# A change to a kernel

A Trainium2 kernel in raw Bass. Each change is traced through the code before it is run; then its result is given, and at the end why.

## The inputs

From the reference program:

~~~python
D_MODEL = 1024
BATCH = 1
SEQ = 128
DEPTH = 2
DEC_BATCH = 1
DEC_SEQ = 512
PAST_LEN = 128
GRID_W = 64
HEAD_DIM = 64
MIX_WIDTH = D_MODEL
GROUP_WIDTH = MIX_WIDTH // 4
N_HEADS_A = GROUP_WIDTH // HEAD_DIM
KV_HEADS_A = 2
Q_PER_KV = N_HEADS_A // KV_HEADS_A
N_HEADS_C = GROUP_WIDTH // HEAD_DIM
N_FOURIER_GROUPS = GROUP_WIDTH // HEAD_DIM
FOURIER_GROUP_DIM = HEAD_DIM
SHORT_CONV = 3
DELTA_CHUNK = 64
Q_BLOCK = 128
ROPE_THETA = 10000.0
D_FF = 2816
N_MOD = 9
EPS = 1e-6
SPLIT_SIZES = (N_HEADS_A * HEAD_DIM, KV_HEADS_A * HEAD_DIM, KV_HEADS_A * HEAD_DIM,
               GROUP_WIDTH, GROUP_WIDTH, GROUP_WIDTH,
               GROUP_WIDTH, GROUP_WIDTH, GROUP_WIDTH, GROUP_WIDTH,
               N_HEADS_C, N_HEADS_C, N_HEADS_C, N_HEADS_C,
               GROUP_WIDTH)
PROJ_WIDTH = sum(SPLIT_SIZES)
kernel_name = 'hybrid_diffusion_parallel_groups_step'
~~~

The reference program's inputs, by name, type and shape:

~~~text
x_prompt: float32 [1, 128, 1024]
x_sample: float32 [1, 512, 1024]
c: float32 [1, 1024]
cache_k: float32 [1, 2, 2, 128, 64]
cache_v: float32 [1, 2, 2, 128, 64]
state_delta: float32 [1, 2, 2, 4, 64, 64]
c_ctx: float32 [1024]
mod_w: float32 [2, 1024, 9216]
mod_b: float32 [2, 9216]
norm_ffn1: float32 [2, 1024]
norm_mix: float32 [2, 1024]
norm_ffn2: float32 [2, 1024]
ffn1_w1: float32 [2, 1024, 2816]
ffn1_w3: float32 [2, 1024, 2816]
ffn1_w2: float32 [2, 2816, 1024]
ffn2_w1: float32 [2, 1024, 2816]
ffn2_w3: float32 [2, 1024, 2816]
ffn2_w2: float32 [2, 2816, 1024]
w_in: float32 [2, 1024, 2576]
w_out: float32 [2, 1024, 1024]
q_norm: float32 [2, 64]
k_norm: float32 [2, 64]
conv_b_w: float32 [2, 3, 256]
conv_c_w: float32 [2, 3, 768]
delta_a_log: float32 [2, 2, 4]
delta_dt_bias: float32 [2, 2, 4]
delta_norm: float32 [2, 64]
final_norm: float32 [1024]
~~~

## The kernel

This version passes the check below. Parts that the changes do not touch are left out, as marked.

~~~python
from contextlib import ExitStack
import concourse.bass as bass
from concourse import mybir
F32 = mybir.dt.float32
F32R = mybir.dt.float32r
ALU = mybir.AluOpType
ACT = mybir.ActivationFunctionType
AX = mybir.AxisListType
P = 128
D = 1024
KC = D // P
DEPTH = 2
CTX, LAT = 128, 512
T = CTX + LAT
NT = T // P
FF = 2816
HEAD = 64
# ... lines 18 to 21 left out
BLK = 256
# ... lines 23 to 31 left out
C_QA, C_KA, C_VA, C_GB, C_GC, C_XB, C_QC, C_KC, C_VC, C_ZC, C_XD = 0, 2, 3, 4, 6, 8, 10, 12, 14, 16, 18
# ... lines 33 to 43 left out
T_TRI = T_NEG + 256
T_SUM = T_TRI + 256
T_BC = T_SUM + 98
T_ROT = T_BC + 7 * 128
T_IDC = T_ROT + 128
T_ALL = T_IDC + CELL
U_COS, U_SIN, U_DFT, U_CL, U_SL, U_CC, U_SCX = 0, 512, 1024, 1280, 1280 + 2048, 1280 + 4096, 1280 + 4096 + 128
# ... lines 51 to 64 left out
    def __init__(self, sem, per_layer, credit=0):
        self.sem, self.per_layer, self.credit = sem, per_layer, credit
    def at(self, layer, n):
        return layer * self.per_layer + (n + self.credit)
def build(nc, a, tables, mixer_tables, outs):
    with ExitStack() as ctx:
        ps_all = ctx.enter_context(nc.psum_tensor("ps", [P, 4096], F32))
        place = [((int(nc.sbuf_base) + 63) // 64) * 64]
        made = {}
        def at(name, cols, dt=F32, offset=None):
            off = place[0] if offset is None else offset
            t = nc.alloc_sbuf_tensor_at(name, [P, cols], dt, offset=off)
            if offset is None:
                place[0] = off + (cols * 4 + 31) // 32 * 32
            made[name] = off
            return t
        xT = at("xT", KC * T)[:].rearrange("p (c t) -> p c t", c=KC)
        hh = at("hh", KC * T, F32R)[:].rearrange("p (c t) -> p c t", c=KC)
        hl = at("hl", KC * T, F32R)[:].rearrange("p (c t) -> p c t", c=KC)
# ... lines 84 to 87 left out
        PT = PTt[:].rearrange("p (c t) -> p c t", c=21)
# ... lines 89 to 91 left out
        PS = PT[:, 20, :]
        tb = at("tb", T_ALL)[:]
# ... lines 94 to 101 left out
        ast = at("ast", 16)[:]
        gsm = at("gsm", 400)[:]
        adt = at("adt", 4)[:]
# ... lines 105 to 112 left out
        rrow = cv
        xcs = at("xcs", 5 * 256, F32, made["hh"] + 4 * T * 4)[:].rearrange("p (t n) -> p t n", t=5)
        kall = ar("kall", A0 + 1280, T)
        vtok = ar("vtok", A0 + 1920, 6 * 128).rearrange("p (t n) -> p t n", t=6)
        pexp = [ar(f"pexp{b}", (A0 + 2688, U_CL)[b], 2 * T).rearrange("p (g t) -> p g t", g=2) for b in range(2)]
        pTs = [ar(f"pTs{g}", (A0 + 3968, U_CL + 2 * T)[g], T).rearrange("p (k n) -> p k n", k=5) for g in range(2)]
# ... lines 119 to 142 left out
        def half(b):
            return slice(CELL * b, CELL * b + CELL)
        def delta_tiles(i):
            return (slice(0, P), slice(0, P)) if i == 0 else (slice(i * P, (i + 1) * P), slice((NT - i) * P, (NT - i + 1) * P))
        oC = PT[:, 0:2, :]
# ... lines 148 to 154 stand in the diff
        rt = PT[:, 10, :]
        ssum = PT[:, 20, :]
        t1 = PT[:, 8:10, :]
        mraw = [PTt[:, 12 * T + 2048 * m:12 * T + 2048 * (m + 1)].rearrange("p (k n) -> p k n", k=KC) for m in range(2)]
        mrow = PTt[:, 12 * T + 4096:12 * T + 5120].rearrange("p (m n) -> p m n", m=2)
# ... lines 160 to 166 stand in the diff
        mask = lambda d, lv: tcol(T_MASK + (d * LEVELS + lv) * CELL, CELL)
        idc = tcol(T_IDC, CELL)
        negm = lambda d: tcol(T_NEG + 128 * d)
        tri = lambda d: tcol(T_TRI + 128 * d)
        def bank(b, n=512, at=0):
            return ps_all[:, b * 512 + at:b * 512 + at + n]
        def pair(q):
            return ps_all[:, q * 1024 + 192:q * 1024 + 832]
        def cells(b, at, n=1):
# ... lines 176 to 179 left out
        def tiles5(b):
            return ps_all[:, b * 512 + 384:b * 512 + 1024].rearrange("p (t n) -> p t n", t=5)
# ... lines 182 to 185 left out
        def ev(name, per_layer, credit=0):
            return Event(S(name), per_layer, credit)
# ... lines 188 to 194 left out
        tables_in, masks_in, out_done, st_in = S("tables_in"), S("masks_in"), S("out_done"), S("st_in")
# ... lines 196 to 207 left out
        mt_in, dft_in, ft_in = ev("mt_in", 16 * 5), ev("dft_in", 16), ev("ft_in", 16)
        cv_ready, cv_used = ev("cv_ready", 6), ev("cv_used", 6)
        ob_ready, ob_hi = ev("ob_ready", 1), ev("ob_hi", 1)
        sq7_ready, nr_done, nq_ready, nrow_ready = (ev(n, 2) for n in ("sq7_ready", "nr_done", "nq_ready", "nrow_ready"))
        bc_done, bc_used = ev("bc_done", 9), ev("bc_used", 9)
        tr_done, tr_used, rot_done, roped = ev("tr_done", 1), ev("tr_used", 1), ev("rot_done", 3), ev("roped", 1)
        nmax_ready, p_exp, p_ready, pT_done, pT_used = (ev(n, 20) for n in ("nmax_ready", "p_exp", "p_ready", "pT_done", "pT_used"))
        s_done, pv_done, pv_used = ev("s_done", 10), ev("pv_done", 10), ev("pv_used", 10)
        f1_done, f1_used, f2_done, f_hi, f_lo = (ev(n, 2) for n in ("f1_done", "f1_used", "f2_done", "f_hi", "f_lo"))
# ... lines 217 to 223 stand in the diff
            ("y", LEVELS), ("ye", YE_TILE), ("p1", LEVELS - 1), ("kb", 1),
            ("wt", 2), ("wte", 2), ("vn", 1), ("vne", 1), ("os", 1), ("ose", 1))) for d in range(2)]
        st_out = ev("st_out", 16 * 4)
        oc_ready, oc_gate, oc_hi, oc_lo = ev("oc_ready", 1), ev("oc_gate", 1), ev("oc_hi", 1), ev("oc_lo", 1)
        kv_out = ev("kv_out", 32)
# ... lines 229 to 242 left out
        def settle(eng):
            eng.sem_inc(settled, 1)
        def raw_count(l, s, use, extra=0):
# ... lines 246 to 251 left out
        def _(sp):
            sp.dma_start(tb[:, 0:T_HEAD], tables[:, 0:T_HEAD]).then_inc(tables_in, 16)
# ... lines 254 to 281 left out
            for l in range(DEPTH):
# ... lines 283 to 299 left out
                for j in range(4):
# ... lines 301 to 303 left out
                    cols = wout[:, j * BLK:(j + 1) * BLK]
# ... lines 305 to 326 left out
        def _(pool):
# ... lines 328 to 342 left out
            def vectors(l):
# ... lines 344 to 350 left out
                for v, name in ((V_QN, "q_norm"), (V_KN, "k_norm"), (V_DN, "delta_norm")):
                    for g in range(2):
                        pool.dma_start(lrow[l][v:v + 1, g * HEAD:(g + 1) * HEAD], a[name][l:l + 1]).then_inc(vec_in[l], 16)
# ... lines 354 to 369 left out
            for l in range(DEPTH):
# ... lines 371 to 374 left out
                settle(pool)
                for lo, hi, there in ((U_DFT, U_CL, dft_in), (U_CL, U_ALL, ft_in), (0, U_DFT, mt_in)):
                    pool.dma_start(ub[:, lo:hi], mixer_tables[:, lo:hi]).then_inc(there.sem, 16)
# ... lines 378 to 383 stand in the diff
                pool.dma_start(vtok[:, 0, :].rearrange("p (h n) -> p h n", h=2),
                               a["cache_v"][0, one].rearrange("o h t n -> (o t) h n")).then_inc(mt_in.sem, 16)
                pool.wait_ge(tr_used.sem, tr_used.at(l, 1))
                settle(pool)
                pool.dma_start(outs[2][0, one].rearrange("o h t n -> (o t) h n"),
                               kct.rearrange("p (h n) -> p h n", h=2)).then_inc(kv_out.sem, 16)
                pool.dma_start(outs[3][0, one].rearrange("o h t n -> (o t) h n"),
                               vtok[:, 5, :].rearrange("p (h n) -> p h n", h=2)).then_inc(kv_out.sem, 16)
# ... lines 392 to 399 left out
                pool.drain().then_inc(oz_ready.sem, 1)
                pool.wait_ge(oz_ready.sem, oz_ready.at(l, 1))
                settle(pool)
                for c in range(2):
                    for g in range(2):
                        pool.dma_start(Slat[64 * g:64 * g + 64, :, c, 64 * g:64 * g + 64],
                                       a["state_delta"][0, one, :, 2 * c + g].rearrange("o d k v -> (o k) d v")).then_inc(st_in, 16)
# ... lines 407 to 429 left out
        def _(pe):
            def fp32(out, lhsT, rhs, start=True, stop=True, loose=False):
                return pe.matmul(out, lhsT, rhs, start=start, stop=stop, skip_group_check=loose)
# ... lines 433 to 560 left out
            for l in range(DEPTH):
# ... lines 562 to 585 left out
                def head_norm_rows(k, chunks):
                    pe.wait_ge(sq7_ready.sem, sq7_ready.at(l, k + 1))
                    for lo, hi in HALVES:
                        for c in range(chunks):
                            mm = fp32(pair(0)[0:14, lo:hi], tb[:, T_SUM + 14 * c:T_SUM + 14 * c + 14],
                                      (sq7 if k == 0 else PT[:, 4:6, :])[:, c, lo:hi], c == 0, c == chunks - 1)
                    mm.then_inc(nr_done.sem, 1)
                def head_norm_spread(k, chunks):
                    pe.wait_ge(nrow_ready.sem, nrow_ready.at(l, k + 1))
                    for c in range(chunks):
                        n = 7 * k + c
                        if c >= 2:
                            pe.wait_ge(bc_used.sem, bc_used.at(l, n - 1))
                        for lo, hi in HALVES:
                            mm = fp32(pair(c % 2)[:, lo:hi], tb[0:14, T_BC + 128 * c:T_BC + 128 * c + 128],
                                      rrow[0:14, 0, lo:hi] if k == 0 else PT[0:14, 8, lo:hi])
                        mm.then_inc(bc_done.sem, 1)
                def fourier_features(c):
                    if c:
                        pe.wait_ge(f_lo.sem, f_lo.at(l, c))
                    for t in range(NT):
                        mm = fp32(ps_all[:, 2816 + t * 256:2816 + (t + 1) * 256], PT[:, C_XD + c, t * P:(t + 1) * P], ub[:, U_DFT:U_DFT + 256])
                    mm.then_inc(f1_done.sem, 1)
                def fourier_tokens(c):
                    pe.wait_ge(f1_used.sem, f1_used.at(l, c + 1))
                    fp32(bank(4, 128, 384), xcs[:, 0, 0:128], ub[:, U_CC:U_CC + 128], True, False)
                    fp32(bank(4, 128, 384), xcs[:, 0, 128:256], ub[:, U_SCX:U_SCX + 128], False, True)
                    for t in range(1, NT):
                        for g in range(2):
                            u0 = (U_CL, U_SL)[g] + (t - 1) * 512
                            mm = fp32(bank(5), xcs[:, t, g * 128:(g + 1) * 128], ub[:, u0:u0 + 512], t == 1 and g == 0, t == NT - 1 and g == 1)
                    mm.then_inc(f2_done.sem, 1)
                pe.wait_ge(masks_in, 16)
                pe.wait_ge(proj_done.sem, proj_done.at(l, 1))
                if l + 1 < DEPTH:
                    pe.wait_ge(vec_in[l + 1], 16 * 12)
# ... lines 622 to 633 stand in the diff
                    pe.transpose(bank(0, 128, (t - 1) * 128), PT[:, C_VA, t * P:(t + 1) * P], ident)
                pe.transpose(bank(1, 128, 0), PT[:, C_VA, 0:P], ident)
# ... lines 636 to 643 stand in the diff
                    n, c = j // 2, j % 2
                    if j:
                        pe.wait_ge(p_exp.sem, p_exp.at(l, 2 * j))
                    for lo, hi in HALVES if n else ((0, P),):
                        for g in range(2):
                            r = half(g)
                            mm = fp32(pair(g)[:, lo:hi], PT[r, C_QA + c, n * P:(n + 1) * P],
                                      kall[r, lo:hi] if n else PT[r, C_KA, lo:hi])
# ... lines 652 to 658 stand in the diff
                    mm.then_inc(pT_done.sem, 1)
                def values(j):
                    keys = range(5) if j >= 2 else (0,)
# ... lines 662 to 704 stand in the diff
                    for h, g in QUADS:
                        r = half(g)
                        mm = fp32(cell(b, at, h, r), lhsT[r, h, :], rhs(r, h))
                    return mm
                def broadcasts(i, d):
                    e, cols, z = dv[d], delta_tiles(i)[d], next_bank(i, d)
                    if i and d == 1:
                        pe.wait_ge(dv[0]["lt"].sem, dv[0]["lt"].at(l, i + 1))
                    elif i:
# ... lines 714 to 725 stand in the diff
                    pe.wait_ge(e["diff"].sem, e["diff"].at(l, i + 1))
                    pe.wait_ge(e["staged"].sem, e["staged"].at(l, i + 1))
                    for h in range(4):
                        g, c = 64 * (h % 2), h // 2
                        kT = PT[g:g + 64, C_KC + c, cols]
                        fp32(bank(z + h % 2, P, c * P), kT, PT[g:g + 64, C_QC + c, cols])
                        mm = fp32(bank(z + h % 2, P, 256 + c * P), kT, b["kbT"][g:g + 64, c, :])
                    mm.then_inc(e["gram"].sem, 1)
# ... lines 734 to 800 left out
                def state_out(i):
                    St = Slat if i else Sctx
                    for d in range(2):
# ... lines 804 to 810 left out
                                     False, True, loose=True)
# ... lines 812 to 822 stand in the diff
                        first_turn(i + 1)
# ... lines 824 to 870 left out
        def _(act):
# ... lines 872 to 884 left out
            def norm(l, st):
                for c in range(KC):
                    act.wait_ge(t1_ready.sem, t1_ready.at(l, 8 * st + c + 1))
                    for s, lo, hi in STREAMS:
                        mm = act.activation(hh[:, c, lo:hi], t1[:, c % 2, lo:hi], ACT.Identity,
                                            bias=mods[l][:, 24 * st + c, s:s + 1])
# ... lines 891 to 895 left out
            def feed_forward(l, f, ahead=None):
# ... lines 897 to 905 left out
                def chunk(i, c, more, q=0, mod=False):
# ... lines 907 to 968 left out
            for l in range(DEPTH):
# ... lines 970 to 987 left out
                act.copy(PS[0:64, :], pair(2)[0:64, :]).then_inc(acc_used.sem, 1)
                act.drain().then_inc(acc_used.sem, 1)
                act.drain().then_inc(proj_done.sem, 1)
                def fourier_features(c):
                    act.wait_ge(f1_done.sem, f1_done.at(l, c + 1))
                    if c:
                        act.wait_ge(f2_done.sem, f2_done.at(l, c))
                    act.copy(xcs, ps_all[:, 2816:4096].rearrange("p (t n) -> p t n", t=5)).then_inc(f1_used.sem, 1)
                def fourier_tokens(c):
                    act.wait_ge(f2_done.sem, f2_done.at(l, c + 1))
                    act.copy(hh[:, 6 + c, :].rearrange("p (t n) -> p t n", t=5), tiles5(4)).then_inc(f_hi.sem, 1)
                for n in range(3):
                    act.activation(sq7[:, n, :], PT[:, NORMS[n], :], ACT.Square)
                for n in range(6):
# ... lines 1002 to 1006 left out
                    if n == 0:
# ... lines 1008 to 1028 stand in the diff
                        act.wait_ge(nmax_ready.sem, nmax_ready.at(l, 2 * j + g + 1))
                        a4 = 4 * (2 * (j % 2) + g)
                        act.activation(pexp[j % 2][:, g, 0:w], pair(g)[:, 0:w], ACT.Exp, bias=ast[:, a4 + 1:a4 + 2],
                                       scale=HEAD ** -0.5, accum_out=ast[:, a4 + 2:a4 + 3]).then_inc(p_exp.sem, 1)
                def turned(j):
# ... lines 1034 to 1036 left out
                    for g in range(2):
                        act.wait_ge(pT_done.sem, pT_done.at(l, 2 * j + g + 1))
                        act.copy(pTs[g][:, 0:w, :], tiles5(4 + 2 * g)[:, 0:w, :]).then_inc(pT_used.sem, 1)
                exps(0)
                for j in range(10):
# ... lines 1042 to 1065 stand in the diff
                    act.activation(b["E"], b["E"], ACT.Exp).then_inc(e["decay"].sem, 1)
                def levels(i):
                    for lv in range(1, LEVELS):
                        for d in range(2):
                            b, e = dd[d], dv[d]
                            act.wait_ge(e["y"].sem, e["y"].at(l, LEVELS * i + lv))
                            act.copy(b["Y"].rearrange("p (k g) t -> p k (g t)", k=2), cells(inverse_bank(d), 0)[:, 0]).then_inc(e["ye"].sem, 1)
# ... lines 1073 to 1077 left out
                def cross(i):
                    for d in range(2):
                        b, e = dd[d], dv[d]
                        act.wait_ge(e["y"].sem, e["y"].at(l, LEVELS * i + LEVELS))
                        act.copy(b["W"][half(1 - d)], hc(bank(out_bank(d), 256, 256)[half(1 - d), :])).then_inc(e["ye"].sem, 1)
                def corner(i):
                    for d in range(2):
                        b, e = dd[d], dv[d]
                        act.wait_ge(e["wt"].sem, e["wt"].at(l, 2 * i + 1))
                        act.mul(b["TF"][half(d), :, half(1 - d)], hc(bank(out_bank(d), 256)[half(d), :]), -1.0).then_inc(e["wte"].sem, 1)
# ... lines 1088 to 1092 left out
                def new_values(i):
                    for d in range(2):
# ... lines 1095 to 1102 stand in the diff
                corner(NT - 1)
                keys_in(NT - 1)
# ... lines 1105 to 1109 left out
                act.activation(PT[0:14, 9, :], pair(0)[0:14, :], ACT.Sqrt, bias=tb[0:14, T_SC + 1:T_SC + 2],
                               scale=1.0 / HEAD).then_inc(nq_ready.sem, 1)
                act.wait_ge(oc_gate.sem, oc_gate.at(l, 1))
                act.copy(hh[:, 4:6, :], oC).then_inc(oc_hi.sem, 1)
# ... lines 1114 to 1126 left out
        def _(ve):
# ... lines 1128 to 1266 left out
            for l in range(DEPTH):
# ... lines 1268 to 1291 left out
                def fourier_lo(c):
                    ve.wait_ge(f_hi.sem, f_hi.at(l, c + 1))
                    ve.tensor_tensor(hl[:, 6 + c, :].rearrange("p (t n) -> p t n", t=5), tiles5(4),
                                     hh[:, 6 + c, :].rearrange("p (t n) -> p t n", t=5).bitcast(F32), ALU.subtract).then_inc(f_lo.sem, 1)
                for n in range(6):
                    if n >= 2:
                        ve.wait_ge(cv_used.sem, cv_used.at(l, n - 1))
# ... lines 1299 to 1313 stand in the diff
                        v = V_QN if n < 2 else V_KN
                        i = ve.scalar_tensor_tensor(PT[:, c, :], PT[:, c, :], vcol[:, v:v + 1], pair(n % 2), ALU.mult, ALU.mult)
# ... lines 1316 to 1324 stand in the diff
                    ve.tensor_tensor(rtmp, bank((2, 3, 6)[n]), ub[:, U_SIN:U_SIN + 512], ALU.mult)
                    ve.tensor_tensor(PT[:, c, CTX:T], PT[:, c, CTX:T], ub[:, U_COS:U_COS + 512], ALU.mult)
                    ve.drain()
                    i = ve.tensor_tensor(kall[:, CTX:T] if c == C_KA else PT[:, c, CTX:T], PT[:, c, CTX:T], rtmp, ALU.add)
                    ve.drain()
                ve.drain().then_inc(roped.sem, 1)
                def peaks(j):
                    w = T if j >= 2 else P
                    ve.wait_ge(s_done.sem, s_done.at(l, j + 1))
                    for g in range(2):
                        a4 = 4 * (2 * (j % 2) + g)
# ... lines 1336 to 1386 stand in the diff
                cg = lambda x: x.rearrange("p (c g) t -> p c g t", c=2)
                def tile(i, d):
                    return 0 if i == 0 else (i, NT - i)[d]
                def col(k, i, d, h, p0=0, p1=P):
                    at = 40 * k + 8 * tile(i, d) + 4 * d + h
                    return gsm[p0:p1, at:at + 1]
                def staging(i, d):
                    b, e, cols = dd[d], dv[d], delta_tiles(i)[d]
# ... lines 1395 to 1400 left out
                    ve.tensor_tensor(b["qg"][i % 3], bb[:, 0], PT[:, C_QC:C_QC + 2, cols], ALU.mult).then_inc(e["staged"].sem, 1)
                def products(i, d):
                    b, e = dd[d], dv[d]
                    ve.wait_ge(e["decay"].sem, e["decay"].at(l, i + 1))
# ... lines 1405 to 1412 left out
                    ve.tensor_tensor(cg(b["X"][i % 2])[r], gram[r, 1, :, :, o], cg(b["E"])[r, :, :, o], ALU.mult).then_inc(e["lt"].sem, 1)
# ... lines 1414 to 1429 left out
                def levels(i):
                    for lv in range(1, LEVELS):
                        for d in range(2):
# ... lines 1433 to 1438 left out
                            else:
                                ve.tensor_tensor(hx(b["W"][half(d)]), hx(b["TJ"][half(d), 0]), cells(z, 128)[half(d), 0], ALU.subtract).then_inc(e["tt"].sem, 1)
# ... lines 1441 to 1450 left out
                def state_step(i):
                    St = Slat if i else Sctx
                    for d in range(2):
                        e, cols = dv[d], delta_tiles(i)[d]
                        ve.wait_ge(e["os"].sem, e["os"].at(l, i + 1))
                        ve.tensor_tensor(oC[:, :, cols], oC[:, :, cols], bank(out_bank(d), 256).rearrange("p (c t) -> p c t", c=2), ALU.add)
                        for c in range(2):
                            for g in range(2):
                                r = slice(64 * g, 64 * g + 64)
                                sv = St[r, d, c, r]
                                w = ve.scalar_tensor_tensor(sv, sv, col(G_EGL, i, d, 2 * c + g, 64 * g, 64 * g + 64),
                                                            bank(out_bank(d), 64, 256 + 128 * c + 64 * g)[r, :],
                                                            ALU.mult, ALU.add)
# ... lines 1464 to 1466 left out
                    staging(0, d)
# ... lines 1468 to 1473 stand in the diff
                        ve.drain()
# ... lines 1475 to 1479 left out
                ve.wait_ge(nq_ready.sem, nq_ready.at(l, 2))
                ve.reciprocal(PT[0:14, 8, :], PT[0:14, 9, :]).then_inc(nrow_ready.sem, 1)
                for c in range(2):
                    ve.wait_ge(bc_done.sem, bc_done.at(l, 8 + c))
                    ve.scalar_tensor_tensor(oC[:, c, :], oC[:, c, :], vcol[:, V_DN:V_DN + 1], pair(c % 2), ALU.mult, ALU.mult).then_inc(bc_used.sem, 1)
                ve.drain()
                ve.tensor_tensor(oC, oC, PT[:, C_ZC:C_ZC + 2, :], ALU.mult).then_inc(oc_gate.sem, 1)
                ve.wait_ge(oc_hi.sem, oc_hi.at(l, 1))
                ve.tensor_tensor(hl[:, 4:6, :], oC, hh[:, 4:6, :].bitcast(F32), ALU.subtract).then_inc(oc_lo.sem, 1)
# ... lines 1489 to 1506 left out
            for t in range(NT):
                ve.wait_ge(fin_t, t + 1)
                ve.tensor_scalar(fin_row[:, t, 0:512], bank(fin_bank(t, 0)), tok_inv[:, t:t + 1], None, ALU.mult).then_inc(fin_e, 1)
def out_residual(ve, l, j, residual, unit_done):
    s, use = (2, 0, 1, 2)[j], (3, 4, 4, 4)[j]
# ... lines 1512 to 1515 left out
def _tables():
    import numpy as np
    p = np.arange(P)
    tb = np.zeros((P, T_ALL))
# ... lines 1520 to 1530 left out
    tb[:, T_NEG + P:T_NEG + 2 * P] = np.where(i <= j, 0, -1e30)
    tb[:, T_TRI:T_TRI + P] = j <= i
    tb[:, T_TRI + P:T_TRI + 2 * P] = j >= i
    for c in range(7):
        for g in range(2):
# ... lines 1536 to 1541 stand in the diff
        for s in range(2):
            tb[32 * g + s, T_SEL + s] = 1
    q = HEAD // 4
# ... lines 1545 to 1595 left out
~~~

## The check

Each version is built for the chip and then run in the instruction-level simulator with its race detector on. The run must end, and the outputs must be finite and agree with the reference within bounds. A version can fail by a data race, a semaphore race, a deadlock, NaN or inf, wrong values, a read of memory that it has not written, or a refusal by the build. The simulator fills memory that was never written with NaN and refuses most reads of bytes that still belong to an earlier tile. The race detector takes semaphore waits and drains, with what follows from them, as order. Queue order serves between TensorE's matmuls and transposes, except in the row-tile case below; on another engine it does not order a compute instruction's write after an earlier compute instruction's read, whatever the distance. It also counts as data races, when nothing orders them, two engines on one PSUM bank and 32-partition quadrant, reads included; two matmuls from different row tiles of one tiling mode into one bank and quadrant; and two Pool instructions in which different Q7 cores both read or both write the same 16 partitions, the cores being counted from each operand's start partition. A wait on an engine's compute instruction covers its earlier compute instructions. Most reads of SBUF or PSUM bytes last written under another tensor's name are refused, padding included.

## Change 1, to the kernel above

~~~diff
--- before.py
+++ after.py
@@ -148,7 +148,9 @@
         ktok = PT[:, 4:6, :].rearrange("p c (t n) -> p c t n", t=NT)
         vtokc = PT[:, 6:8, :].rearrange("p c (t n) -> p c t n", t=NT)
         gcr = PT[0:8, 8, :]
-        er = PT[0:8, 9, :]
+        er = PT[64:72, 9, :]
+        br = PT[64:72, 20, :]
+        sg = PT[0:8, 9, :]
         Sctx = PT[:, 2, 0:512].rearrange("p (d c n) -> p d c n", d=2, c=2)
         Slat = PT[:, 3, 0:512].rearrange("p (d c n) -> p d c n", d=2, c=2)
         sqr = PT[:, 10:12, :]
@@ -160,7 +162,7 @@
         sil = PT[:, 8:10, :]
         gf = PT[:, 10:12, :]
         gk = lambda i: gsm[:, 40 * i:40 * i + 40].rearrange("p (t e) -> p t e", t=NT)
-        G_BETA, G_G, G_GC, G_EG, G_BG, G_KD, G_EGL, G_T = range(8)
+        G_BETA, G_G, G_GC, G_EG, G_BG, G_KD, G_EGL, G_T, G_ALL = range(9)
         def tcol(c, n=128):
             return tb[:, c:c + n]
         ident, ones = tcol(T_ID), tcol(T_ONE)
@@ -217,7 +219,7 @@
         e_rows, rows_ready, e_ln = ev("e_rows", 1), ev("rows_ready", 1), ev("e_ln", 1)
         sp_x = ev("sp_x", 1)
         gt_done, gt_used, gc_done, gc_ready, gexp_ready, gcol_ready = (ev(n, 1) for n in ("gt_done", "gt_used", "gc_done", "gc_ready", "gexp_ready", "gcol_ready"))
-        gr_done, gr_used, kv_done, kv_used = ev("gr_done", 1), ev("gr_used", 1), ev("kv_done", 4), ev("kv_used", 4)
+        gr_done, gr_used, kv_done, kv_used = ev("gr_done", 2), ev("gr_used", 2), ev("kv_done", 4), ev("kv_used", 4)
         oz_ready = ev("oz_ready", 1)
         dv = [dict((n, ev(f"{n}{d}", k * NT)) for n, k in (
             ("bcast", 1), ("diff", 1), ("decay", 1), ("staged", 1), ("gram", 1), ("lt", 1), ("bm", LEVELS), ("b1", 1), ("tt", TT_TILE),
@@ -378,6 +380,7 @@
                 for g, name in enumerate(("delta_a_log", "delta_dt_bias")):
                     pool.dma_start(adt[32:40, g:g + 1], a[name][one].rearrange("o d (h u) -> (o d h) u", u=1)).then_inc(mt_in.sem, 16)
                 pool.wait_ge(bc_used.sem, bc_used.at(l, 7))
+                pool.wait_ge(mt_in.sem, mt_in.at(l, 48))
                 settle(pool)
                 pool.dma_start(ckr.rearrange("p (h n) -> p h n", h=2),
                                a["cache_k"][0, one].rearrange("o h t n -> (o t) h n")).then_inc(mt_in.sem, 16)
@@ -622,12 +625,11 @@
                     pe.transpose(bank(2, 128), lrow[l + 1], ident).then_inc(vecT_done, 1)
                 pe.wait_ge(dft_in.sem, dft_in.at(l, 16))
                 fourier_features(0)
+                head_norm_rows(0, 7)
                 pe.wait_ge(ft_in.sem, ft_in.at(l, 16))
                 fourier_tokens(0)
-                head_norm_rows(0, 7)
+                head_norm_spread(0, 7)
                 fourier_features(1)
-                head_norm_spread(0, 7)
-                fourier_tokens(1)
                 pe.wait_ge(bc_used.sem, bc_used.at(l, 7))
                 pe.wait_ge(mt_in.sem, mt_in.at(l, 80))
                 for t in range(1, NT):
@@ -636,8 +638,10 @@
                 pe.transpose(bank(1, 128, 128), PT[:, C_KA, 0:P], ident)
                 pe.transpose(bank(1, 128, 256), ckr, ident).then_inc(tr_done.sem, 1)
                 for n, c in enumerate((C_QA, C_QA + 1, C_KA)):
+                    if n == 2:
+                        pe.wait_ge(f1_used.sem, f1_used.at(l, 2))
                     fp32(bank((2, 3, 6)[n]), tcol(T_ROT), PT[:, c, CTX:T]).then_inc(rot_done.sem, 1)
-                pe.wait_ge(f_lo.sem, f_lo.at(l, 2))
+                fourier_tokens(1)
                 pe.wait_ge(roped.sem, roped.at(l, 1))
                 pe.wait_ge(tr_used.sem, tr_used.at(l, 1))
                 def scores(j):
@@ -652,7 +656,7 @@
                     mm.then_inc(s_done.sem, 1)
                 def turn(j, g):
                     pe.wait_ge(p_ready.sem, p_ready.at(l, 2 * j + g + 1))
-                    if j and g == 0:
+                    if j and g == 1:
                         pe.wait_ge(pv_used.sem, pv_used.at(l, j))
                     for t in range(5 if j >= 2 else 1):
                         mm = pe.transpose(tiles5(4 + 2 * g)[:, t, :], pexp[j % 2][:, g, t * P:(t + 1) * P], ident)
@@ -662,43 +666,51 @@
                     pe.wait_ge(pT_used.sem, pT_used.at(l, 2 * j + 2))
                     for t in keys:
                         for g in range(2):
-                            mm = fp32(bank(4, P)[half(g), :], vtok[:, t if j >= 2 else 5, half(g)], pTs[g][:, t, :], t == 0, t == keys[-1])
+                            mm = fp32(bank(6, P)[half(g), :], vtok[:, t if j >= 2 else 5, half(g)], pTs[g][:, t, :], t == 0, t == keys[-1])
                     mm.then_inc(pv_done.sem, 1)
-                scores(0)
-                for j in range(10):
-                    turn(j, 0)
-                    if j < 9:
-                        scores(j + 1)
-                    turn(j, 1)
-                    values(j)
-                pe.wait_ge(pv_used.sem, pv_used.at(l, 10))
-                for k, (chunk) in enumerate((C_KC, C_KC + 1, C_VC, C_VC + 1)):
+                def gate_sums():
+                    pe.wait_ge(gt_used.sem, gt_used.at(l, 1))
+                    for d in range(2):
+                        fp32(bank(4, 40).rearrange("p (t d h) -> p t d h", t=NT, d=2)[:, :, d, :], tri(d), gk(G_G)[:, :, 4 * d:4 * d + 4])
+                    fp32(bank(4, 40, 40), ones, gk(G_G)).then_inc(gc_done.sem, 1)
+                def beta_rows():
+                    pe.wait_ge(p_exp.sem, p_exp.at(l, 20))
+                    for t in range(NT):
+                        mm = fp32(tiles5(0)[64:72, t, :], gk(G_BETA)[:, t, :], ident)
+                    mm.then_inc(gr_done.sem, 1)
+                def decay_rows():
+                    for t in range(NT):
+                        pe.transpose(tiles5(2)[0:8, t, :], gk(G_GC)[:, t, :], ident)
+                        mm = fp32(tiles5(2)[64:72, t, :], gk(G_GC)[:, t, :], ident)
+                    mm.then_inc(gr_done.sem, 1)
+                def key_turns(k):
                     if k >= 2:
                         pe.wait_ge(kv_used.sem, kv_used.at(l, k - 1))
                     for t in range(NT):
-                        mm = pe.transpose(tiles5((4, 6)[k % 2])[:, t, :], PT[:, chunk, t * P:(t + 1) * P], ident)
+                        mm = pe.transpose(tiles5((4, 6)[k % 2])[:, t, :], PT[:, (C_KC, C_KC + 1, C_VC, C_VC + 1)[k], t * P:(t + 1) * P], ident)
                     mm.then_inc(kv_done.sem, 1)
+                scores(0)
                 pe.wait_ge(rows_ready.sem, rows_ready.at(l, 1))
+                for t in range(NT):
+                    pe.transpose(bank(1, 8, 384 + 8 * t), PS[0:8, t * P:(t + 1) * P], ident[0:8, 0:8])
+                for t in range(NT):
+                    mm = pe.transpose(bank(7, 8, 8 * t), PS[32:40, t * P:(t + 1) * P], ident[32:40, 32:40])
+                mm.then_inc(gt_done.sem, 1)
                 pe.wait_ge(f_lo.sem, f_lo.at(l, 2))
-                settle(pe)
-                for t in range(NT):
-                    pe.transpose(bank(0, 8, 8 * t), PS[0:8, t * P:(t + 1) * P], ident[0:8, 0:8])
-                for t in range(NT):
-                    mm = pe.transpose(bank(2, 8, 8 * t), PS[32:40, t * P:(t + 1) * P], ident[32:40, 32:40])
-                mm.then_inc(gt_done.sem, 1)
-                pe.wait_ge(gt_used.sem, gt_used.at(l, 1))
-                for d in range(2):
-                    fp32(bank(1, 40).rearrange("p (t d h) -> p t d h", t=NT, d=2)[:, :, d, :], tri(d), gk(G_G)[:, :, 4 * d:4 * d + 4])
-                fp32(bank(1, 40, 40), ones, gk(G_G)).then_inc(gc_done.sem, 1)
-                pe.wait_ge(gc_ready.sem, gc_ready.at(l, 1))
-                for t in range(NT):
-                    mm = pe.transpose(tiles5(2)[0:8, t, :], gk(G_GC)[:, t, :], ident)
-                mm.then_inc(gr_done.sem, 1)
-                pe.wait_ge(gr_used.sem, gr_used.at(l, 1))
-                pe.wait_ge(gcol_ready.sem, gcol_ready.at(l, 1))
-                pe.wait_ge(kv_used.sem, kv_used.at(l, 4))
-                pe.wait_ge(oz_ready.sem, oz_ready.at(l, 1))
-                pe.wait_ge(st_in, 48 + 64 * (l + 1))
+                for j in range(10):
+                    if j < 9:
+                        scores(j + 1)
+                    else:
+                        pe.wait_ge(gc_ready.sem, gc_ready.at(l, 1))
+                        beta_rows()
+                    turn(j, 0)
+                    if j == 9:
+                        decay_rows()
+                    turn(j, 1)
+                    values(j)
+                    if j == 1:
+                        gate_sums()
+                pe.wait_ge(gr_used.sem, gr_used.at(l, 2))
                 settle(pe)
                 h2 = lambda b: bank(b, 256).rearrange("p (c t) -> p c t", c=2)
                 def in_cells(b, at, lhsT, rhs):
@@ -714,12 +726,10 @@
                         for o in range(2):
                             pe.wait_ge(dv[o]["tt"].sem, dv[o]["tt"].at(l, TT_TILE * (i - 1) + 1))
                     for h in range(4):
-                        r = 4 * d + h
+                        r, c = 4 * d + h, h // 2
+                        sel = tb[64:72, T_BC + 128 * (2 * d + c):T_BC + 128 * (2 * d + c) + 128]
                         fp32(bank(z, P, P * h), ident[0:8, r:r + 1].to_broadcast([8, P]), gcr[:, cols])
-                    for c in range(2):
-                        sel = tb[0:8, T_BC + 128 * (2 * d + c):T_BC + 128 * (2 * d + c) + 128]
-                        fp32(bank(z + 1, 128, 128 * c), sel, er[:, cols])
-                        mm = fp32(bank(z + 1, 128, 256 + 128 * c), sel, PS[0:8, cols])
+                        mm = fp32(bank(z + 1, 128, 256 * (h % 2) + 128 * c), sel, (er, br)[h % 2][:, cols])
                     mm.then_inc(e["bcast"].sem, 1)
                 def grams(i, d):
                     b, e, cols, z = dd[d], dv[d], delta_tiles(i)[d], next_bank(i, d)
@@ -812,11 +822,19 @@
                         for c in range(2):
                             mm = fp32(bank(out_bank(d), 128, 256 + 128 * c), b["kdec"][:, c, :], b["vnew"][:, c, :])
                         mm.then_inc(e["os"].sem, 1)
-                for d in range(2):
-                    broadcasts(0, d)
-                for d in range(2):
-                    grams(0, d)
+                broadcasts(0, 0)
+                pe.wait_ge(pv_used.sem, pv_used.at(l, 10))
+                key_turns(0)
+                broadcasts(0, 1)
+                key_turns(1)
+                grams(0, 0)
+                key_turns(2)
+                grams(0, 1)
+                key_turns(3)
                 first_turn(0)
+                pe.wait_ge(kv_used.sem, kv_used.at(l, 4))
+                pe.wait_ge(oz_ready.sem, oz_ready.at(l, 1))
+                pe.wait_ge(st_in, 48 + 64 * (l + 1))
                 for i in range(NT):
                     levels(i)
                     if i + 1 < NT:
@@ -1008,21 +1026,30 @@
                         fourier_features(0)
                     if n == 3:
                         sq.then_inc(sq7_ready.sem, 1)
-                        fourier_tokens(0)
                 act.activation(PT[:, C_ZC:C_ZC + 2, :], PT[:, C_ZC:C_ZC + 2, :], ACT.Silu)
                 act.drain()
                 act.wait_ge(nr_done.sem, nr_done.at(l, 1))
                 act.activation(rrow[0:14, 1, :], pair(0)[0:14, :], ACT.Sqrt, bias=tb[0:14, T_SC + 1:T_SC + 2],
                                scale=tb[0:14, T_SC:T_SC + 1]).then_inc(nq_ready.sem, 1)
-                fourier_features(1)
+                fourier_tokens(0)
                 act.wait_ge(ob_ready.sem, ob_ready.at(l, 1))
                 act.copy(hh[:, 2:4, :], PT[:, C_GB:C_GB + 2, :]).then_inc(ob_hi.sem, 1)
-                fourier_tokens(1)
+                act.wait_ge(mt_in.sem, mt_in.at(l, 48))
+                act.activation(sg, PS[0:8, :], ACT.Exp, scale=-1.0)
+                act.activation(adt[32:40, 2:3], adt[32:40, 0:1], ACT.Exp).then_inc(e_rows.sem, 1)
+                act.wait_ge(sp_x.sem, sp_x.at(l, 1))
+                act.activation(PT[32:40, 9, :], PS[32:40, :], ACT.Abs)
+                act.drain()
+                act.activation(PT[32:40, 9, :], PT[32:40, 9, :], ACT.Exp, scale=-1.0)
+                act.drain()
+                act.activation(PT[32:40, 9, :], PT[32:40, 9, :], ACT.Ln, bias=ones[32:40, 0:1]).then_inc(e_ln.sem, 1)
+                fourier_features(1)
                 act.wait_ge(tr_done.sem, tr_done.at(l, 1))
                 act.copy(vtok[:, 1:5, :], bank(0).rearrange("p (t n) -> p t n", t=4))
                 act.copy(vtok[:, 5, :], bank(1, 128))
                 act.copy(kct, bank(1, 128, 128))
                 act.copy(kall[:, 0:P], bank(1, 128, 256)).then_inc(tr_used.sem, 1)
+                fourier_tokens(1)
                 def exps(j):
                     w = T if j >= 2 else P
                     for g in range(2):
@@ -1042,24 +1069,17 @@
                     turned(j)
                     if j < 9:
                         exps(j + 1)
-                act.activation(er, PS[0:8, :], ACT.Exp, scale=-1.0)
-                act.activation(adt[32:40, 2:3], adt[32:40, 0:1], ACT.Exp).then_inc(e_rows.sem, 1)
-                act.wait_ge(sp_x.sem, sp_x.at(l, 1))
-                act.activation(PT[32:40, 9, :], PS[32:40, :], ACT.Abs)
-                act.drain()
-                act.activation(PT[32:40, 9, :], PT[32:40, 9, :], ACT.Exp, scale=-1.0)
-                act.drain()
-                act.activation(PT[32:40, 9, :], PT[32:40, 9, :], ACT.Ln, bias=ones[32:40, 0:1]).then_inc(e_ln.sem, 1)
-                for k in range(4):
+                    if j == 3:
+                        act.wait_ge(gc_ready.sem, gc_ready.at(l, 1))
+                        act.activation(gk(G_EG), gk(G_GC), ACT.Exp)
+                        act.activation(gk(G_KD), gk(G_T), ACT.Exp)
+                        act.activation(gk(G_EGL), gk(G_ALL), ACT.Exp).then_inc(gexp_ready.sem, 1)
+                act.wait_ge(gr_done.sem, gr_done.at(l, 2))
+                act.copy(gcr.rearrange("p (t n) -> p t n", t=5), tiles5(2)[0:8])
+                act.activation(er.rearrange("p (t n) -> p t n", t=5), tiles5(2)[64:72], ACT.Exp).then_inc(gr_used.sem, 1)
+                def key_tiles(k):
                     act.wait_ge(kv_done.sem, kv_done.at(l, k + 1))
                     act.copy((ktok, vtokc)[k // 2][:, k % 2], tiles5((4, 6)[k % 2])).then_inc(kv_used.sem, 1)
-                act.wait_ge(gc_ready.sem, gc_ready.at(l, 1))
-                act.activation(gk(G_EG), gk(G_GC), ACT.Exp)
-                act.activation(gk(G_KD), gk(G_T), ACT.Exp)
-                act.activation(gk(G_EGL), bank(1, 40, 40).rearrange("p (t e) -> p t e", t=NT), ACT.Exp).then_inc(gexp_ready.sem, 1)
-                act.wait_ge(gr_done.sem, gr_done.at(l, 1))
-                act.copy(gcr.rearrange("p (t n) -> p t n", t=5), tiles5(2)[0:8])
-                act.activation(er.rearrange("p (t n) -> p t n", t=5), tiles5(2)[0:8], ACT.Exp).then_inc(gr_used.sem, 1)
                 def decay(i, d):
                     b, e = dd[d], dv[d]
                     act.wait_ge(e["diff"].sem, e["diff"].at(l, i + 1))
@@ -1095,8 +1115,12 @@
                         b, e = dd[d], dv[d]
                         act.wait_ge(e["vn"].sem, e["vn"].at(l, i + 1))
                         act.copy(b["vnew"], bank(out_bank(d), 256, 256).rearrange("p (c t) -> p c t", c=2)).then_inc(e["vne"].sem, 1)
-                for d in range(2):
-                    decay(0, d)
+                key_tiles(0)
+                decay(0, 0)
+                key_tiles(1)
+                decay(0, 1)
+                key_tiles(2)
+                key_tiles(3)
                 for i in range(NT):
                     levels(i)
                     cross(i)
@@ -1299,15 +1323,15 @@
                     conv(cv[:, n % 2, :], PT[:, C_QC + n, :], lambda j, n=n: V_CONVC + 6 * j + n).then_inc(cv_ready.sem, 1)
                 for c in range(2):
                     if c:
-                        fourier_lo(0)
+                        ve.wait_ge(nq_ready.sem, nq_ready.at(l, 1))
+                        ve.reciprocal(rrow[0:14, 0, :], rrow[0:14, 1, :]).then_inc(nrow_ready.sem, 1)
                     ve.tensor_tensor(PT[:, C_XB + c, :], PT[:, C_XB + c, :], PT[:, C_GC + c, :], ALU.mult)
                     ve.drain()
                     conv(PT[:, C_GC + c, :], PT[:, C_XB + c, :], lambda j, c=c: V_CONVB + 2 * j + c)
                     ve.drain()
                     i = ve.tensor_tensor(PT[:, C_GB + c, :], PT[:, C_GB + c, :], PT[:, C_GC + c, :], ALU.mult)
                 i.then_inc(ob_ready.sem, 1)
-                ve.wait_ge(nq_ready.sem, nq_ready.at(l, 1))
-                ve.reciprocal(rrow[0:14, 0, :], rrow[0:14, 1, :]).then_inc(nrow_ready.sem, 1)
+                fourier_lo(0)
                 for n, c in enumerate(NORMS):
                     ve.wait_ge(bc_done.sem, bc_done.at(l, n + 1))
                     if n < 3:
@@ -1316,9 +1340,19 @@
                     else:
                         i = ve.tensor_tensor(PT[:, c, :], PT[:, c, :], pair(n % 2), ALU.mult)
                     i.then_inc(bc_used.sem, 1)
+                    if n == 1:
+                        ve.wait_ge(mt_in.sem, mt_in.at(l, 48))
+                        ve.tensor_scalar(PS[32:40, :], PS[32:40, :], adt[32:40, 1:2], None, ALU.add).then_inc(sp_x.sem, 1)
+                    if n == 3:
+                        ve.wait_ge(e_rows.sem, e_rows.at(l, 1))
+                        ve.tensor_scalar(PS[0:8, :], sg, 1.0, None, ALU.add)
+                    if n == 5:
+                        ve.wait_ge(e_ln.sem, e_ln.at(l, 1))
+                        ve.scalar_tensor_tensor(PS[32:40, :], PS[32:40, :], 0.0, PT[32:40, 9, :], ALU.max, ALU.add)
+                        ve.drain()
+                        ve.tensor_scalar(PS[32:40, :], PS[32:40, :], adt[32:40, 2:3], -1.0, ALU.mult, ALU.mult).then_inc(rows_ready.sem, 1)
                 ve.wait_ge(ob_hi.sem, ob_hi.at(l, 1))
                 ve.tensor_tensor(hl[:, 2:4, :], PT[:, C_GB:C_GB + 2, :], hh[:, 2:4, :].bitcast(F32), ALU.subtract)
-                fourier_lo(1)
                 ve.wait_ge(mt_in.sem, mt_in.at(l, 80))
                 for n, c in enumerate((C_QA, C_QA + 1, C_KA)):
                     ve.wait_ge(rot_done.sem, rot_done.at(l, n + 1))
@@ -1336,51 +1370,48 @@
                         ve.tensor_reduce(ast[:, a4:a4 + 1], pair(g)[:, 0:w], AX.X, ALU.max)
                         ve.drain()
                         ve.tensor_scalar(ast[:, a4 + 1:a4 + 2], ast[:, a4:a4 + 1], -HEAD ** -0.5, None, ALU.mult).then_inc(nmax_ready.sem, 1)
-                def scales(j):
+                def scale(j, g):
                     w = T if j >= 2 else P
-                    for g in range(2):
-                        a4 = 4 * (2 * (j % 2) + g)
-                        ve.wait_ge(p_exp.sem, p_exp.at(l, 2 * j + g + 1))
-                        ve.reciprocal(ast[:, a4 + 3:a4 + 4], ast[:, a4 + 2:a4 + 3])
-                        ve.drain()
-                        ve.tensor_scalar(pexp[j % 2][:, g, 0:w], pexp[j % 2][:, g, 0:w], ast[:, a4 + 3:a4 + 4], None, ALU.mult).then_inc(p_ready.sem, 1)
+                    a4 = 4 * (2 * (j % 2) + g)
+                    ve.wait_ge(p_exp.sem, p_exp.at(l, 2 * j + g + 1))
+                    ve.reciprocal(ast[:, a4 + 3:a4 + 4], ast[:, a4 + 2:a4 + 3])
+                    ve.drain()
+                    ve.tensor_scalar(pexp[j % 2][:, g, 0:w], pexp[j % 2][:, g, 0:w], ast[:, a4 + 3:a4 + 4], None, ALU.mult).then_inc(p_ready.sem, 1)
                 def heads_out(j):
                     n, c = j // 2, j % 2
                     ve.wait_ge(pv_done.sem, pv_done.at(l, j + 1))
                     hs = hh[:, c, n * P:(n + 1) * P]
-                    ve.tensor_copy(hs, bank(4, P))
+                    ve.tensor_copy(hs, bank(6, P))
                     ve.drain()
-                    ve.tensor_tensor(hl[:, c, n * P:(n + 1) * P], bank(4, P), hs.bitcast(F32), ALU.subtract).then_inc(pv_used.sem, 1)
+                    ve.tensor_tensor(hl[:, c, n * P:(n + 1) * P], bank(6, P), hs.bitcast(F32), ALU.subtract).then_inc(pv_used.sem, 1)
+                def gate_columns():
+                    ve.wait_ge(gc_done.sem, gc_done.at(l, 1))
+                    ve.tensor_copy(gsm[:, 40 * G_ALL:40 * G_ALL + 40], bank(4, 40, 40))
+                    ve.tensor_copy(gk(G_GC), bank(4, 40).rearrange("p (t e) -> p t e", t=NT))
+                    ve.drain()
+                    ve.tensor_tensor(gk(G_T), gk(G_ALL), gk(G_GC), ALU.subtract)
+                    ve.drain()
+                    ve.tensor_scalar(gk(G_T), gk(G_T), 0.0, None, ALU.min).then_inc(gc_ready.sem, 1)
                 peaks(0)
+                fourier_lo(1)
+                ve.wait_ge(gt_done.sem, gt_done.at(l, 1))
+                ve.reciprocal(gsm[:, 0:40], bank(1, 40, 384))
+                ve.tensor_copy(gsm[:, 40:80], bank(7, 40)).then_inc(gt_used.sem, 1)
                 for j in range(10):
-                    scales(j)
+                    scale(j, 0)
+                    if j:
+                        heads_out(j - 1)
+                    scale(j, 1)
                     if j < 9:
                         peaks(j + 1)
-                    heads_out(j)
-                ve.tensor_scalar(PS[32:40, :], PS[32:40, :], adt[32:40, 1:2], None, ALU.add).then_inc(sp_x.sem, 1)
-                ve.wait_ge(e_rows.sem, e_rows.at(l, 1))
-                ve.tensor_scalar(PS[0:8, :], er, 1.0, None, ALU.add)
-                ve.wait_ge(e_ln.sem, e_ln.at(l, 1))
-                ve.scalar_tensor_tensor(PS[32:40, :], PS[32:40, :], 0.0, PT[32:40, 9, :], ALU.max, ALU.add)
-                ve.drain()
-                ve.tensor_scalar(PS[32:40, :], PS[32:40, :], adt[32:40, 2:3], -1.0, ALU.mult, ALU.mult).then_inc(rows_ready.sem, 1)
-                ve.wait_ge(gt_done.sem, gt_done.at(l, 1))
-                ve.reciprocal(gsm[:, 0:40], bank(0, 40))
-                ve.tensor_copy(gsm[:, 40:80], bank(2, 40)).then_inc(gt_used.sem, 1)
-                ve.wait_ge(gc_done.sem, gc_done.at(l, 1))
-                ve.tensor_copy(gk(G_GC), bank(1, 40).rearrange("p (t e) -> p t e", t=NT))
-                ve.drain()
-                ve.tensor_tensor(gk(G_T), bank(1, 40, 40).rearrange("p (t e) -> p t e", t=NT), gk(G_GC), ALU.subtract)
-                ve.drain()
-                ve.tensor_scalar(gk(G_T), gk(G_T), 0.0, None, ALU.min).then_inc(gc_ready.sem, 1)
-                ve.wait_ge(gexp_ready.sem, gexp_ready.at(l, 1))
-                ve.tensor_tensor(gk(G_BG), gk(G_BETA), gk(G_EG), ALU.mult)
-                ve.reciprocal(PS[0:8, :], PS[0:8, :])
-                ve.drain().then_inc(gcol_ready.sem, 1)
-                ve.wait_ge(kv_used.sem, kv_used.at(l, 4))
-                ve.wait_ge(gr_used.sem, gr_used.at(l, 1))
-                ve.wait_ge(oz_ready.sem, oz_ready.at(l, 1))
-                ve.wait_ge(st_in, 48 + 64 * (l + 1))
+                    if j == 1:
+                        gate_columns()
+                    if j == 4:
+                        ve.wait_ge(gexp_ready.sem, gexp_ready.at(l, 1))
+                        ve.tensor_tensor(gk(G_BG), gk(G_BETA), gk(G_EG), ALU.mult)
+                ve.wait_ge(gr_done.sem, gr_done.at(l, 1))
+                ve.tensor_copy(br.rearrange("p (t n) -> p t n", t=5), tiles5(0)[64:72]).then_inc(gr_used.sem, 1)
+                heads_out(9)
                 settle(ve)
                 id4 = idc.rearrange("p (o n) -> p o n", o=1).to_broadcast([P, 4, CELL])
                 hx = lambda x: x.rearrange("p (k g) t -> p k (g t)", k=2)
@@ -1468,6 +1499,9 @@
                 for d in range(2):
                     products(0, d)
                 first_inverse(0)
+                ve.wait_ge(kv_used.sem, kv_used.at(l, 4))
+                ve.wait_ge(oz_ready.sem, oz_ready.at(l, 1))
+                ve.wait_ge(st_in, 48 + 64 * (l + 1))
                 for i in range(NT):
                     levels(i)
                     if i + 1 < NT:
@@ -1536,6 +1570,8 @@
             r = 2 * c + g
             tb[64 * g:64 * g + 64, T_SUM + 14 * c + r] = 1
             tb[r, T_BC + 128 * c + 64 * g:T_BC + 128 * c + 64 * g + 64] = HEAD ** -0.5 if c >= 5 else 1
+            if c < 4:
+                tb[HEAD + r, T_BC + 128 * c + 64 * g:T_BC + 128 * c + 64 * g + 64] = 1
             tb[r, T_SC] = 1.0 / HEAD if c < 3 else 1
     tb[:, T_SC + 1] = EPS
     for g in range(4):
~~~

### Trace

1. The diff, in order.
   - Views: `er` moves to `PT[64:72, 9]`; `br` at `PT[64:72, 20]` and `sg` at `PT[0:8, 9]` are new.
   - `G_ALL` = 8 is added in gsm. `gr_done` and `gr_used` now count 2 per layer.
   - Pool waits for mt_in 48 before the cache loads.
   - PE: Fourier and norm reordered, values go to bank 6, gate transposes to banks 1 and 7, gate sums to bank 4, beta rows to banks 0-1, decay rows to banks 2-3, key turns placed among the first broadcasts and grams.
   - ACT and VE: gate rows computed early, `scales` split, `heads_out` one trip late; VE's `kv_used`/`oz_ready`/`st_in` waits moved below `first_inverse(0)`, and PE's below `first_turn(0)`.
   - Tables: ones at rows 64-71 of T_BC.

2. mt_in: can 48 be met by the wrong DMAs? A layer gives table 16, adt 16+16, ckr 16, vtok 16, in all 80. The new Pool `wait_ge(mt_in.sem, mt_in.at(l, 48))` stands before the last two, so the early waits on ACT and VE are exact; layer 1 waits for 128.

3. Start of the layer on PE. `fourier_features(0)` fills columns 2816-4095 (banks 5-7), and `head_norm_rows` uses banks 0-1. `fourier_tokens(0)` waits for f1_used 1 and writes banks 4-5. The spread needs nrow_ready 1.
   - VE takes nq_ready at c = 1, and ACT raises it after nr_done, for which `head_norm_rows` itself waits only for sq7_ready.
   - `fourier_lo(0)` needs f_hi 1, from ACT after f2_done 1, already issued by PE before the spread. No cycle.
   - `fourier_features(1)` waits for f_lo 1, so banks 4-5 are read out.

4. Does `sg` destroy a live C_XB+1 (chunk 9)? ACT writes it after `ob_ready`, and VE's last conv and multiply from that chunk precede that increment.

5. Gate rows. VE n=1 adds the bias and raises sp_x; ACT had already read `PS[0:8]` and raised e_rows. VE n=3 writes `PS[0:8]` after e_rows. VE n=5 waits for e_ln, whose ACT chain waited for sp_x, so VE's own earlier write of `PS[32:40]` is complete. ACT has drains between Abs, Exp and Ln. Operands stay on partitions 0-7 or 32-39. rows_ready covers all of it.

6. Do `fourier_features(1)` and `ckr` meet? Features now follow the spread, while Pool loads ckr after bc_used 7. The placement of `ckr` is left out. The printed tie of that load to bc_used 7 is consistent with reuse of the `rrow` area, but does not prove it. It stays open and carries no finding.

7. Rotation and tokens(1). Banks 2 and 3 are free at bc_used 7, and bank 6 waits for f1_used 2. `fourier_tokens(1)` writes banks 4-5 with f1_used 2 and f_lo 1 passed. Its tables from U_CL share columns with `pexp[1]` if `ar` and `ub` share a base. exps(1) follows nmax_ready 3, after s_done 2, after those matmuls on PE. Ordered either way.

8. Gate transposes. scores(0) writes only columns 192-319 of banks 0 and 2. The transposes take bank 1 at 384-423 (K rows 0-7) and bank 7 at 0-39 (K rows 32-39): two row tiles, two banks. The first later writer of bank 1 is scores(2), behind p_exp 4. That needs nmax_ready 4 from peaks(1), after VE's gt reads. Bank 7 is next written in turn(2,1), later still.

9. Trip j=0: turn(0,0) writes bank 4 after f_lo 2. turn(0,1) writes bank 6 at 384; ACT copies it; values(0) waits pT_used 2 and writes bank 6 at 0-127. The two halves are separate quadrants, so a start flag in one does not clear the other.
   - j=1: turn(1,1) waits for pv_used 1, given by heads_out(0) between scale(1,0) and scale(1,1). heads_out(0) needs pv_done 1 only. turn(1,0) touches bank 4, which values(0)'s pT_used wait freed.

10. `gate_sums` after values(1) writes bank 4 columns 0-79. VE reads it in `gate_columns`. Can turn(2,0) overlap that read? It waits for p_ready 5 from scale(2,0), issued after `gate_columns`, and a wait on a VE instruction covers earlier ones. The reverse wait holds too: values(1) needs p_ready 4 from scale(1,1), which precedes `gate_columns`. No cycle. G_ALL occupies columns 320-359 of 400.

11. ACT after j=3 waits for gc_ready, raised in VE's trip 1. VE at j=4 waits for gexp_ready, raised after exps(4), whose peaks(4) is in VE's trip 3. A middle trip therefore proceeds.

12. Trip j=9: beta_rows waits for p_exp 20, which frees banks 0-3 of both readers. VE copies `tiles5(0)[64:72]` after gr_done 1; ACT reads `tiles5(2)` after 2. turn(9,1) needs pv_used 9 from heads_out(8), before VE's gr_done wait. gr_used is raised by two engines, but PE waits only for the full 2 (4 in layer 1), so no single increment satisfies it.

13. Broadcasts. sel row 64+r is 1 at 128c+64g with r = 2c+g; index 2d+c gives 4d+2c+g, the gate column. Columns for h=0..3 are 0, 256, 128, 384 with er, br, er, br, equal to the old layout. Bank z takes only row tile 0 and bank z+1 only row tile 64, which keeps what the Trainium skill's PSUM page requires: two row tiles of one tiling mode never write one bank and quadrant at once. The operands share start partition 64.

14. Key turns. k=0 (banks 4-5) and k=1 (banks 6-7) follow pv_used 10. k=2 needs kv_used 1, k=3 needs kv_used 2. ACT gives the second after decay(0,0), which needs diff from VE staging and so only broadcasts(0,0). PE issued that first. `next_bank(0, d)` is left out; banks 0-3 are what the gr_used wait frees.

15. Are ktok, vtokc, the zeroed oC or states read before the moved waits? The first visible reads of oC and St are in `state_step`, below them. Visible parts of staging and products read feature-major PT and the grams. Whether the left-out staging lines or `first_inverse` read ktok, or reuse bytes that Pool clears or its output DMAs still read, cannot be seen.

16. Removed waits. gcol_ready guarded the old `PS[0:8]` reciprocal, which is gone, since `br` comes from G_BETA. G_BG is written and used on VE, with later semaphore chains between. The removed `settle(pe)` raises a semaphore that no printed line waits on.

17. Weighing. No printed line shows a race, cycle or wrong index. The riskiest new access is the bank 4 read in `gate_columns` beside turn(2,0), closed by `pe.wait_ge(p_ready.sem, p_ready.at(l, 2 * j + g + 1))`. The remaining doubt is a data race behind the lowered oz_ready wait or at ckr, in unseen placements. The forecast is a pass.

Verdict before the run: it passes the check (chance of passing: 70 in 100).

### Result

The version passed the check. It also gave the right result on a Trainium2 chip.

## Why change 1 passed

A near version failed with a data race:

~~~text
PsumBankConflict: PSUM bank conflict (core 0): Activation READ(ps) and the earlier PE WRITE(ps) both use PSUM bank 1, partitions 0-31, and nothing orders them: the earlier instruction is PE instruction #4650 and engine Activation is only synchronized with PE instructions through #4642.
Prior Instruction I-3216 :  PE Matmult out=[dt.float32@ps_set+928:[[4096, 128], [1, 8]]] in=[dt.float32@tb_70_set:[[2738, 8], [1, 8]], dt.float32@PT_67_set+13312:[[13440, 8], [1, 128]]] start_tensor_calc=True stop_tensor_calc=True is_transpose=True tile_size=(32, 128) tile_position=(0, 0) 
[cut]
~~~

From that version to this one:

~~~diff
--- before.py
+++ after.py
@@ -642,10 +642,4 @@
                         pe.wait_ge(f1_used.sem, f1_used.at(l, 2))
                     fp32(bank((2, 3, 6)[n]), tcol(T_ROT), PT[:, c, CTX:T]).then_inc(rot_done.sem, 1)
-                pe.wait_ge(rows_ready.sem, rows_ready.at(l, 1))
-                for t in range(NT):
-                    pe.transpose(bank(1, 8, 384 + 8 * t), PS[0:8, t * P:(t + 1) * P], ident[0:8, 0:8])
-                for t in range(NT):
-                    mm = pe.transpose(bank(7, 8, 8 * t), PS[32:40, t * P:(t + 1) * P], ident[32:40, 32:40])
-                mm.then_inc(gt_done.sem, 1)
                 fourier_tokens(1)
                 pe.wait_ge(roped.sem, roped.at(l, 1))
@@ -697,4 +691,10 @@
                     mm.then_inc(kv_done.sem, 1)
                 scores(0)
+                pe.wait_ge(rows_ready.sem, rows_ready.at(l, 1))
+                for t in range(NT):
+                    pe.transpose(bank(1, 8, 384 + 8 * t), PS[0:8, t * P:(t + 1) * P], ident[0:8, 0:8])
+                for t in range(NT):
+                    mm = pe.transpose(bank(7, 8, 8 * t), PS[32:40, t * P:(t + 1) * P], ident[32:40, 32:40])
+                mm.then_inc(gt_done.sem, 1)
                 pe.wait_ge(f_lo.sem, f_lo.at(l, 2))
                 for j in range(10):
~~~

The gate transposes write bank 1 from column 384, while ACT copies `bank(1, 128)`, `bank(1, 128, 128)` and `bank(1, 128, 256)` out of the same bank. The columns are disjoint, but the Trainium skill's PSUM page counts collisions by bank and 32-partition quadrant, reads included. In this version `pe.wait_ge(tr_used.sem, tr_used.at(l, 1))` stands before `scores(0)` and so before the transposes. ACT raises `tr_used` on the last of those copies.

The near version issued the transposes before `fourier_tokens(1)`, ahead of that wait. Their only new wait, `rows_ready`, comes from VE and says nothing about ACT's copies. The message's write at 928 is 512 + 384 + 32, the t = 4 transpose into bank 1, with ACT reading partitions 0-31. ACT had waited only for `tr_done`. Three rotation matmuls and five transposes after it make eight, which fits #4642 to #4650; the ACT read is likely one of the three bank 1 copies, since the message does not name it.

Later writers are held too: `scores(2)` waits for `p_exp` 4, which follows VE's `gt_used` reads through `peaks(1)`. In the old code these transposes came after attention and used banks 0 and 2.

The trace in hindsight. The forecast was right, but the near failure's hazard was not tested. Step 8 came closest: it cleared scores(0) and the later writers of bank 1, yet left out ACT's earlier copies from that bank, and no step cites `tr_used`. Step 17 named the bank 4 read as riskiest; that read is properly ordered.

Step 5: "ACT had already read `PS[0:8]`" is false as an order. Nothing puts VE's n = 1 add after that read; it is harmless because the add touches rows 32-39, and VE's write of rows 0-7 waits for `e_rows`.

Steps 6, 14 and 15 rested on left-out placements of `ckr`, `next_bank` and the staging lines; the pass settles these doubts for the checker, and the chip result was right.

To carry over. When PE writes are moved earlier into a PSUM bank at free columns, list the engines still reading any column of that bank and quadrant, and find the PE wait on the last such read before the moved writes.
